# A change to a kernel

A Trainium2 kernel in Tile. Each change is traced through the code before it is run; then its result is given, and at the end why.

## The inputs

From the reference program:

~~~python
D_MODEL = 1024
BATCH = 1
SEQ = 512
DEPTH = 2
A_GROUPS = 8
A_GROUP_DIM = 64
A_WIDTH = A_GROUPS * A_GROUP_DIM
A_CHUNK = 128
B_HEADS = 8
B_HEAD_DIM = 64
B_WIDTH = B_HEADS * B_HEAD_DIM
B_BRANCHES = ((128, 1), (512, 4), (2048, 16))
B_BLOCK = 128
C_HEADS = 4
C_DK = 128
C_DV = 256
C_GATE_RANK = 16
C_TAU = 16.0
C_CHUNK = 64
D_FF = 2816
CONV_W = 3
EPS = 1e-6
NEG = -1e30
N_EVEN = (DEPTH + 1) // 2
N_ODD = DEPTH // 2
EVEN_IN = 2 * A_WIDTH + 3 * B_WIDTH
ODD_IN = 2 * C_HEADS * C_DK + 2 * C_HEADS * C_DV + C_GATE_RANK
N_HEADS_ATTN = 8
HEAD_DIM = 64
N_KV_GROUPS = 2
HEADS_PER_GROUP = N_HEADS_ATTN // N_KV_GROUPS
D_ATTN = N_HEADS_ATTN * HEAD_DIM
D_KV = N_KV_GROUPS * HEAD_DIM
D_CONV = D_MODEL - D_ATTN
CONV_WIDTH = 3
CMP_BLOCK = 32
CMP_STRIDE = 16
CMP_OVERLAP = CMP_BLOCK // CMP_STRIDE
CMP_HIDDEN = 256
SEL_BLOCK = 64
SEL_RATIO = SEL_BLOCK // CMP_STRIDE
N_SELECT = 16
WINDOW = 512
Q_BLOCK = 128
ROPE_THETA = 500000.0
ROPE_DIM = HEAD_DIM // 4
NEG_INF = -1e30
def setup_inputs(seed=0):
    out = dict(first_inputs(seed))
    for name, value in second_inputs(seed + 1).items():
        if name != "x":
            out[name + "_2"] = value
    return out
def setup_inputs(seed=0):
    import zlib
    import numpy as np
    out = dict(_drawn_inputs(seed))
    spreads = {}
    factors = {'ev_a_ln_b': 8.0,
     'ev_q_g': 5.195,
     'ev_k_g': 4.489,
     'ffn_conv_b': 4.357,
     'cmp_pe_k_2': 8.0,
     'cmp_pe_v_2': 2.941,
     'ffn2_norm_post_2': 2.714}
    for name, (base, spread) in spreads.items():
        noise = np.random.default_rng([zlib.crc32(name.encode()), seed]).standard_normal(out[name].shape)
        drawn = base * np.exp(spread * noise) if base else spread * noise
        out[name] = __import__('jax').numpy.asarray(drawn.astype(out[name].dtype))
    for name, factor in factors.items():
        out[name] = (out[name] * factor).astype(out[name].dtype)
    return out
~~~

## The kernel

This version passes the check below. Parts that the changes do not touch are left out, as marked.

~~~python
from contextlib import ExitStack
import heapq
import math
from itertools import chain
import concourse.bass as bass
import concourse.tile as tile
from concourse import mybir
F32 = mybir.dt.float32
F32R = mybir.dt.float32r
I32 = mybir.dt.int32
AF = mybir.ActivationFunctionType
ALU = mybir.AluOpType
AX = mybir.AxisListType
S = 512
D = 1024
NT = 4
KB = 8
# ... lines 18 to 20 left out
def rows(ap, n):
    return bass.AP(tensor=ap.tensor, offset=ap.offset, ap=[[0, 128], [1, n]])
HALF = [slice(0, 512), slice(512, 1024)]
def tok(t):
    return slice(t * 128, t * 128 + 128)
class Core:
    def __init__(self, ctx, tc):
# ... lines 28 to 31 left out
        self.arena = pool("arena", bufs=1)
        self.wraw = pool("wraw", bufs=2)
        self.wsp = pool("wsp", bufs=11)
        self.tmp = pool("tmp", bufs=2)
        self.tiny = pool("tiny", bufs=3)
        self.diag = pool("diag", bufs=3)
        self.psum = pool("psum", bufs=8, space=bass.MemoryType.PSUM)
# ... lines 39 to 45 stand in the diff
        heapq.heappush(self.queue, (self.clk + us, self.seq, tag, fn))
    def pop(self):
        fn = heapq.heappop(self.queue)[3]
        was, self.inside = self.inside, True
        fn()
        self.inside = was
    def tick(self):
        while not self.inside and self.queue and self.queue[0][0] <= self.clk:
            self.pop()
    def ensure(self, tag):
        while any(e[2] == tag for e in self.queue):
            self.pop()
    def flush(self):
        while self.queue:
            self.pop()
    def mm(self, out, a, b, start, stop, us=None, loose=False):
# ... lines 62 to 68 left out
    def tr(self, out, src):
        self.clk += 0.213
        self.nc.tensor.transpose(out, src, self.ident)
        self.tick()
    def mm3(self, out, a, b, start, stop):
        self.mm(out, a[0], b[0], start, False)
        self.mm(out, a[0], b[1], False, False)
        return self.mm(out, a[1], b[0], False, stop)
    def bank(self, shape=(128, 512)):
        return self.psum.tile(list(shape), F32, name="ps")
    def big(self, shape, dtype=F32, name="big"):
        return self.arena.tile(list(shape), dtype, name=name, tag="big", bufs=4)
    def mid(self, shape, dtype=F32, name="mid"):
        return self.arena.tile(list(shape), dtype, name=name, tag="mid", bufs=7)
    def small(self, n, name="sm"):
        return self.arena.tile([128, n], F32, name=name, tag="sm", bufs=1)
    def load(self, ap, shape):
        raw = self.wraw.tile(list(shape), F32, name="raw")
# ... lines 87 to 94 stand in the diff
        self.split_to(hi, lo, src)
        return hi, lo
    def rstd(self, ss, n, w, k=1.0):
        nc = self.nc
        r = self.tiny.tile([128, w], F32, name="rstd")
        nc.vector.tensor_scalar(r, ss, 1.0 / (n * k * k), EPS / (k * k), op0=ALU.mult, op1=ALU.add)
        nc.gpsimd.tensor_tensor(r, r, self.mhalf.to_broadcast([128, w]), op=ALU.pow)
        return r
    def new_xt(self):
        self.xh = self.big([128, KB, S], F32R, "xth")
# ... lines 105 to 115 stand in the diff
        nc = self.nc
        x = self.x[t]
        acc = acc or [self.bank() for _ in range(2)]
        xp = self.tmp.tile([128, D], F32, name="xn")
        ss = self.tiny.tile([128, 2], F32, name="ss2")
# ... lines 121 to 130 stand in the diff
                for j in range(4):
                    self.mm(ps[:, j], xp[:, tok(4 * b + j)], dg, True, True, us=0.213)
                put(t, b, ps)
        self.after(wait, pe, ("xt", t))
    def new_forms(self):
        self.sums = []
        self.raw4 = self.big([128, 4, 4, 256], F32, "raw4")
# ... lines 138 to 141 left out
    def put_forms(self, t, b, ps):
# ... lines 143 to 153 left out
        else:
# ... lines 155 to 163 left out
                nc.gpsimd.tensor_sub(q[1], q[1], q[3])
                form("s4", q[1])
            self.sums.append(sums)
    def need_x(self, *ts):
        for t in ts:
            self.ensure(("xt", t))
# ... lines 170 to 198 stand in the diff
        if tok_outer:
            for t in range(NT):
                self.need_x(t)
                ps = self.bank()
                for k in range(KB):
                    step(ps, t, k)
                    yield
                evac(t, ps)
        else:
            self.need_x(*range(NT))
            ps = [self.bank() for _ in range(NT)]
            for k in range(KB):
                for t in range(NT):
                    step(ps[t], t, k)
                    yield
            for t in range(NT):
                evac(t, ps[t])
    def proj_feat(self, w, c0, n, evac):
        self.need_x(*range(NT))
        raw = self.load(w[:, c0:c0 + n].rearrange("(k p) c -> p k c", p=128), (128, KB, n))
        w2 = [self.piece(raw[:, 4 * q:4 * q + 4]) for q in range(2)]
        ps = self.bank()
# ... lines 221 to 224 left out
    def ffn_weights(self, w, p):
        nc = self.nc
        raw = self.load(w[:, p * 256:p * 256 + 256].rearrange("(k p) c -> p k c", p=128), (128, KB, 256))
# ... lines 228 to 234 left out
        def rest():
# ... lines 236 to 238 left out
    def ffn(self, wg, wu, wd, finish, conv=None, late=4):
# ... lines 240 to 257 left out
        live, ahead = {}, 2
        def quad(d, j, e):
            return d[:, j].rearrange("p (a e c) -> p a e c", a=2, e=2)[:, :, e]
        def half(bank, e):
            return bank[:, 256 * e:256 * e + 256].rearrange("p (a c) -> p a c", a=2)
        def first(m):
            w, n, p = todo[m]
            r, b21, rest = self.ready.pop() if self.ready else self.ffn_weights(w, p)
# ... lines 266 to 289 left out
        def last(m):
            _, n, p = todo[m]
# ... lines 292 to 300 left out
                c = self.tmp.tile([128, 2, S], F32, name="xn")
# ... lines 302 to 325 left out
        jit = [self.mid([128, 2, 2, S], F32R, "jit") for _ in range(2)]
        def part(f):
            q = jit[f // 2 % 2][:, f % 2]
            self.split_to(q[:, 0], q[:, 1], h3[f // 8][:, f % 8])
            return q[:, 0], q[:, 1]
        self.outproj(wd, FB, part, late, finish)
    def stack_q(self, q2, t, pt):
        nc = self.nc
        for e in range(2):
# ... lines 335 to 341 stand in the diff
            n = max(256, (u.i + 1) * 128)
            ps = self.bank()
            self.mm(ps[:, :n], u.q, u.kh[:, :n], True, False)
            self.mm(ps[:, :n], u.q, u.kl[:, :n], False, True)
            s = srings[m % ns]
            nm = self.tiny.tile([128, 1], F32, name="nm")
            den = self.tiny.tile([128, 1], F32, name="den")
            m0 = 384 - 128 * u.i
            nc.vector.tensor_tensor_reduce(out=s[:, :n], in0=ps[:, :n], in1=mask8[:, m0:m0 + n], scale=-0.125,
                                           scalar=3e38, op0=ALU.add, op1=ALU.min, accum_out=nm)
            nc.scalar.activation(s[:, :n], s[:, :n], AF.Exp, bias=nm, scale=-1.0, accum_out=den)
            rec = self.tiny.tile([128, 1], F32, name="rec")
            nc.vector.reciprocal(rec, den)
            dg = self.diag.tile([128, 128], F32, name="dg")
            if u.gate is None:
                nc.gpsimd.tensor_scalar(dg, self.ident, rec, None, op0=ALU.mult)
            else:
                nc.gpsimd.tensor_scalar(dg, self.ident, rec, u.gate, op0=ALU.mult, op1=ALU.mult)
            return lambda: probs(m, u, s, dg)
        def probs(m, u, s, dg):
            pt = self.bank()
            for j in range(u.i + 1):
                self.mm(pt[:, tok(j)], s[:, tok(j)], dg, True, True, us=0.213)
            hi, lo = prings[m % np_]
# ... lines 366 to 368 left out
        def values(u, hi, lo):
            po = u.out()
            dst = po.tile[:64, tok(u.i)]
            with ExitStack() as st:
                if po.last is not None:
                    st.enter_context(self.tc.issue_after(po.last.ins))
                for j in range(u.i + 1):
                    vh, vl = u.v(j)
# ... lines 377 to 382 left out
        def turn():
            if s1:
                s2.append(s1.pop(0)())
            if len(s2) > 1 or not s1:
                s2.pop(0)()
            if fill is not None:
                fill(share)
        for m, u in enumerate(units):
            if u.before is not None:
                u.before()
# ... lines 393 to 400 stand in the diff
        self.fresh, self.mix, self.next_w = True, None, None
    def start(self):
        self.buf = self.k.big([128, 2, D], F32, "gains")
        for e, g in enumerate((self.post, self.pre)):
            if g is not None:
                self.k.nc.sync.dma_start(self.buf[:, e], rows(g, D))
    def __call__(self, t, acc):
        k, nc = self.k, self.k.nc
        x = k.x[t]
        if self.mix is not None:
            yc, rs = self.mix
# ... lines 412 to 417 left out
        else:
            post = self.buf[:, 0]
            sq = k.tmp.tile([128, D], F32, name="xn")
            ss = k.tiny.tile([128, 2], F32, name="ss2")
            for b in range(2):
                nc.scalar.activation(sq[:, HALF[b]], acc[b], AF.Square, scale=1 / (32 * self.scale),
                                     accum_out=ss[:, b:b + 1])
            nc.vector.tensor_mul(acc[0], acc[0], post[:, HALF[0]])
            r = k.inv(ss, EPS / self.scale ** 2)
            nc.vector.tensor_mul(acc[1], acc[1], post[:, HALF[1]])
            for b in range(2):
                nc.vector.scalar_tensor_tensor(x[:, HALF[b]], acc[b], r, x[:, HALF[b]], op0=ALU.mult, op1=ALU.add)
                if self.out is not None:
                    nc.sync.dma_start(self.out[tok(t), HALF[b]], x[:, HALF[b]])
        if self.out is None:
# ... lines 433 to 439 stand in the diff
        self.tile, self.last = tile, None
class Unit:
    def __init__(self, **k):
        self.gate = self.done = self.before = None
        self.start = self.stop = True
        self.__dict__.update(k)
def go(gen):
    for _ in gen:
        pass
def even_mixer(k, p, late, finish):
    nc, tc = k.nc, k.tc
    cst = k.mid([128, 1928], F32, "cst")
    cut = {}
    at = 0
    for n, w in (("ln_g", 512), ("ln_b", 512), ("q_g", 64), ("k_g", 64)):
        cut[n] = cst[:, at:at + w]
        nc.sync.dma_start(cut[n], rows(p[n], w))
        at += w
    for n, w in (("mask8", 640), ("low", 128), ("bsT", 8)):
        cut[n] = cst[:, at:at + w]
# ... lines 460 to 470 stand in the diff
        st = k.tiny.tile([128, 6], F32, name="st")
        mv = k.tiny.tile([128, 2], F32, name="mv")
        nc.vector.bn_stats(st, g)
        nc.vector.bn_aggr(mv, st)
        r = k.rstd(mv[:, 1:2], 1.0, 1)
        nc.vector.tensor_scalar(g, g, mv[:, 0:1], r, op0=ALU.subtract, op1=ALU.mult)
        nc.vector.tensor_mul(g, g, lg)
        nc.vector.tensor_add(g, g, lb)
        k.split_to(vnh[:, t], vnl[:, t], g)
    go(k.proj_tok(p["w_in"], 512, 512, ev_v, tok_outer=True))
    wsr = k.load(p["wsT"], (128, 8, 128))
    nc.vector.tensor_mul(wsr, wsr, low.unsqueeze(1).to_broadcast([128, 8, 128]))
    ws = [k.piece(wsr[:, 4 * q:4 * q + 4]) for q in range(2)]
    def chunk(f):
        ps = k.bank((128, 2, 4, 64))
        for e in range(2):
# ... lines 487 to 500 stand in the diff
    kn = k.mid([128, NT, 8, 64], F32, "kn")
    def qk_norm(ps, g, dst):
        p3 = ps.rearrange("p (h c) -> p h c", h=8)
        sq = k.tmp.tile([128, 512], F32, name="xn")
        nc.scalar.activation(sq, ps, AF.Square)
        ss = k.tiny.tile([128, 8], F32, name="ss8")
        nc.vector.reduce_sum(ss, sq.rearrange("p (h c) -> p h c", h=8), axis=AX.X)
        r = k.rstd(ss, 64, 8)
        nc.vector.tensor_mul(dst, p3, r.unsqueeze(2).to_broadcast([128, 8, 64]))
        nc.vector.tensor_mul(dst, dst, g.unsqueeze(1).to_broadcast([128, 8, 64]))
    def ev_q(t, ps):
        qn = k.tmp.tile([128, 8, 64], F32, name="xn")
        qk_norm(ps, gq, qn)
        def pe():
            pt = k.bank((128, 4, 128))
            for j in range(4):
                k.tr(pt[:, j], qn[:, 2 * j:2 * j + 2])
            k.stack_q(q2, t, pt)
# ... lines 519 to 533 stand in the diff
        def pe():
# ... lines 535 to 542 stand in the diff
        def out(po=po):
            if po.tile is None:
                po.tile = k.bank()
            return po
        def done(po=po, h=h):
# ... lines 548 to 554 stand in the diff
            if i == 0 and h < 7:
                u.before = lambda h=h: kf.update({h + 1: keys(h + 1)})
# ... lines 557 to 579 stand in the diff
    go(k.proj_tok(p["w_in"], 1024, 512, lambda t, ps: ev_v(t, ps, 0), tok_outer=True))
    b = k.mid([128, 4, S], F32, "b")
    la = k.mid([128, 4, S], F32, "la")
    ga = k.tmp.tile([16, S], F32, name="xn")
    def ev_ga(ps):
        nc.scalar.copy(ga, ps[:16])
        k.after(2, log_a, "ga")
    def log_a():
# ... lines 588 to 593 left out
        nc.scalar.activation(la, la, AF.Exp, scale=-1.0)
        nc.scalar.activation(la, la, AF.Ln, bias=1.0)
        nc.vector.tensor_sub(la, b, la)
        for h in range(4):
            for t in range(NT):
                nc.vector.tensor_tensor_scan(b[:, h, tok(t)], k.ones.to_broadcast([128, 128]), la[:, h, tok(t)], 0.0,
                                             op0=ALU.mult, op1=ALU.add)
    go(k.proj_feat(p["w_in"], 3072, 16, ev_ga))
    go(k.proj_tok(p["w_in"], 1536, 512, lambda t, ps: ev_v(t, ps, 512)))
# ... lines 603 to 726 stand in the diff
    c16 = k.const.tile([128, NT, 16], F32, name="c16")
    s16 = k.const.tile([128, NT, 16], F32, name="s16")
    pi = k.tmp.tile([128, NT], I32, name="xn")
    nc.sync.dma_start(pi, pos.rearrange("o (t p) -> p (o t)", p=128))
    wk = k.mid([128, 128], F32, "wk")
    pf, fr = wk[:, 0:NT], wk[:, 8:16]
    nc.vector.tensor_copy(pf, pi)
    nc.sync.dma_start(fr, rows(inv_freq, 8))
    ang, q, r = [wk[:, c:c + 32].rearrange("p (t f) -> p t f", t=NT) for c in (32, 64, 96)]
    nc.vector.tensor_mul(ang, pf.unsqueeze(2).to_broadcast([128, NT, 8]), fr.unsqueeze(1).to_broadcast([128, NT, 8]))
    big = 1.5 * 2.0 ** 23
    nc.vector.tensor_scalar(q, ang, 1.0 / (2 * math.pi), None, op0=ALU.mult)
    nc.vector.tensor_scalar(q, q, big, None, op0=ALU.add)
    nc.vector.tensor_scalar(q, q, -big, None, op0=ALU.add)
    rest, part = 2 * math.pi, ang
    for bits in (5, 13, 21, None):
# ... lines 743 to 745 left out
        part = r
# ... lines 747 to 755 left out
def hybrid_mixer(k, p, cs, late, finish):
    nc, tc = k.nc, k.tc
    w_in = p["w_in"]
    c16, s16 = cs
    cst = k.mid([128, 2048], F32, "cst")
    at = [0]
# ... lines 762 to 769 left out
    small = {}
    for n, sh in (("pe", (2, 16)), ("cw", (3, 4)), ("gn", (8,)), ("cm", (NT, NCMP)), ("rv", (1,)), ("causal", (640,))):
        small[n] = cell(*sh)
# ... lines 773 to 786 left out
    kk, vv = (kkt[:, 0], kkt[:, 1]), (vvt[:, 0], vvt[:, 1])
# ... lines 788 to 801 left out
    def keys(t, src, kind):
        kd = kds[count[0] % 4]
        count[0] += 1
        nc.scalar.copy(kd, src.rearrange("p (g c) -> p g c", g=2).unsqueeze(2).to_broadcast([128, 2, 2, 64]))
        rope(kd.rearrange("p g e c -> p (g e) c"), t, 4)
        def pe():
            ps = k.bank((128, 4, 128))
            for g in range(2):
                k.tr(ps[:, g], kd[:, g])
            k.split_to(kk[0][:, 2 * kind:2 * kind + 2, tok(t)], kk[1][:, 2 * kind:2 * kind + 2, tok(t)],
                       ps[:, :2])
        k.after(3, pe, ("kk", t))
    def ev_b(t, ps):
        cd = k.tmp.tile([128, 4, 2, 64], F32, name="xn")
        nc.scalar.copy(cd, ps[:, 0:256].rearrange("p (g c) -> p g c", g=4).unsqueeze(2).to_broadcast([128, 4, 2, 64]))
        def pe():
            pk = k.bank((128, 4, 128))
            for c in range(4):
                k.tr(pk[:, c], cd[:, c])
            c0 = t * 128
            nc.scalar.copy(k2[0:64, :, c0:c0 + 128], pk[0:64])
            e = 1 if t == 0 else 0
            nc.vector.tensor_copy(k2[64:128, :, c0 + e - 1:c0 + 127], pk[64:128, :, e:])
# ... lines 825 to 827 left out
    go(k.proj_tok(w_in, 512, 512, ev_b, tok_outer=True))
    flat = {}
    def flats(kind):
        f = k.tmp.tile([128, 16, 2, NCMP], F32, name="xn")
        for g in range(2):
            for u in range(2):
                src = k2[:, 2 * kind + g, 16 * u:496 + 16 * u].rearrange("p (n l e) -> p l n e", n=NCMP, l=8)
                nc.vector.tensor_add(f[:, 8 * u:8 * u + 8, g], src[:, :, :, 0],
                                     small["pe"][:, kind, 8 * u:8 * u + 8].unsqueeze(2).to_broadcast([128, 8, NCMP]))
        dst = k.mid([128, 16, 2, 2 * NCMP], F32R, "flat")
# ... lines 838 to 850 left out
    go(k.proj_tok(w_in, 1024, 280, ev_c, tok_outer=True))
    def ev_a(t, ps):
        rq = k.tmp.tile([128, 8, 64], F32, name="xn")
        nc.scalar.copy(rq, ps.rearrange("p (h c) -> p h c", h=8))
        def raw():
            pt = k.bank((128, 4, 128))
# ... lines 857 to 861 left out
        def turned():
            pt = k.bank((128, 4, 128))
            for j in range(4):
                k.tr(pt[:, j], rq[:, 2 * j:2 * j + 2])
            k.stack_q(q2, t, pt)
        k.after(1, raw, ("q", t))
    nc.gpsimd.memset(kc, 0.0)
    def hidden(kind, w1):
        ps = k.bank()
        for q in range(2):
            raw = k.load(w1[q * 1024:q * 1024 + 1024].rearrange("(l p) c -> p l c", p=128), (128, 8, 256))
# ... lines 873 to 880 left out
        h = k.tmp.tile([124, 256], F32, name="xn")
# ... lines 882 to 885 left out
        ps = k.bank((128, 2, 2, 62))
# ... lines 887 to 895 left out
        nc.scalar.activation(hu, hu, AF.Exp, scale=-2 * (2 / math.pi) ** 0.5)
# ... lines 897 to 901 left out
            hv = k.tmp.tile([128, 2, 2, 4, 32], F32, name="xn")
# ... lines 903 to 908 left out
        ps = k.bank((128, 2, NCMP))
# ... lines 910 to 921 left out
    def comp_scores(t):
        k.ensure(("q", t))
        ps = k.bank((128, 4, 128))
# ... lines 925 to 932 left out
        mx = k.tiny.tile([128, 8], F32, name="mx")
        nc.vector.reduce_max(mx, s3, axis=AX.X)
        nc.vector.tensor_sub(s3, s3, mx.unsqueeze(2).to_broadcast([128, 8, NCMP]))
        nc.scalar.activation(s3, s3, AF.Exp, scale=0.125)
# ... lines 937 to 943 left out
        def turn():
            ps = k.bank((128, 2, 128))
            for g in range(2):
                k.tr(ps[:, g], sc[:, 4 * g:4 * g + 4])
            nc.scalar.copy(pc[:, :, tok(t)], ps)
        k.after(6, turn, "pc")
    q2 = k.big([128, 8, S], F32R, "q2")
    qr = k.mid([128, 4, S], F32, "qr")
    go(k.proj_tok(w_in, 0, 512, ev_a, tok_outer=True))
    k.ensure("fl")
    def others():
        yield from hidden(0, p["w1_k"])
        yield from hidden(1, p["w1_v"])
        yield from conv_steps(k, p, small["cw"], small["gn"], w_in)
    rest = others()
    def fill(us):
        end = k.clk + us
        while k.clk < end:
            if next(rest, 0) is None:
                continue
            break
    p["sq"] = misc[:, 1536:2048]
    oT = k.mid([128, 4, S], F32, "oT")
    oq = misc[:, 1024:1536]
    pr = k.mid([128, 4, S], F32R, "pr")
    sr = k.mid([128, 4, S], F32, "sr")
    units, early = [], []
    for h in range(8):
# ... lines 972 to 977 left out
        def comp(ps, start, h=h, g=g):
            a = 32 * (h % 4)
            k.mm(ps[:64], vc[a:a + 32, g], pc[a:a + 32, g], start, True, us=0.86)
        def done(po=po, h=h, b=b, comp=comp):
            dst = oT[b:b + 64, h // 2]
# ... lines 983 to 999 left out
        for i in range(NT):
            for kind in range(2):
# ... lines 1002 to 1010 left out
                units.append(u)
    k.attend(units, causal, [sr[:, j] for j in range(4)], [(pr[:, 2 * j], pr[:, 2 * j + 1]) for j in range(2)],
             fill=fill, share=1.2)
    go(rest)
    k.flush()
    hs = k.big([128, 4, 2, S], F32R, "hs")
    ss = k.bank()
    for t in range(NT):
# ... lines 1019 to 1030 stand in the diff
    else:
        sq = k.tmp.tile([128, S], F32, name="xn")
        k.nc.scalar.activation(sq, src, AF.Square)
        k.nc.gpsimd.tensor_add(acc, acc, sq)
def conv_steps(k, p, cw, gn, w_in):
    nc = k.nc
    cv = k.mid([128, 4, S], F32, "cv")
    for f in range(4):
# ... lines 1039 to 1042 left out
        u = k.tmp.tile([128, S], F32, name="xn")
# ... lines 1044 to 1047 left out
        nc.scalar.activation(y, u, AF.Copy, scale=cw[:, 2, f:f + 1])
        for j in (1, 2):
            nc.vector.scalar_tensor_tensor(y[:, j:], u[:, :S - j], cw[:, 2 - j, f:f + 1], y[:, j:],
                                           op0=ALU.mult, op1=ALU.add)
        yield from k.proj_feat(w_in, 1304 + 128 * f, 128, lambda ps: ev(ps, "b"))
        nc.vector.tensor_mul(y, keep["b"], y)
        for e in ((), (0, 1), (2,), (3,))[f]:
            squares(k, p["sq"], cv[:, e], e == 0)
    yc = p["yc"] = k.big([128, NT, D], F32, "yc")
    hc = k.big([128, 4, 2, S], F32R, "hc")
    ws, rs = [], []
    for e in range(2):
# ... lines 1060 to 1066 stand in the diff
            k.mm(ss[:, t:t + 1], p["sq"][:, tok(t)], k.ones, True, True, us=0.06)
        rs.append(k.rstd(ss[:, 0:NT], 512, NT))
    k.after(3, norm, "cn")
    for t in range(NT):
        for b in range(2):
            ps = k.bank()
            for f in range(4):
                k.mm3(ps, (hc[:, f, 0, tok(t)], hc[:, f, 1, tok(t)]), ws[f][b], f == 0, f == 3)
# ... lines 1075 to 1098 stand in the diff
            if l % 2 == 0:
                p = {n: a["ev_" + n] for n in ("w_in", "ln_g", "ln_b", "wsT", "bsT", "q_g", "k_g", "w_out")}
                p.update(mask8=a["mask8"], low=a["low"])
                even_mixer(k, p, LATE, fin)
            else:
                p = {n: a["od_" + n] for n in ("w_in", "w_a2", "ba", "head_g", "w_out")}
                p.update(low=a["low"])
                gla_mixer(k, p, LATE, fin)
            pre = a["norm_mix_g"][l + 1] if l + 1 < DEPTH else a["ffn1_norm_pre_2"][0]
            fin = Finish(k, pre=pre, forms=l + 1 == DEPTH)
            if l + 1 == DEPTH:
                fin.next_w = a["ffn1_w_gate_2"][0]
            k.ffn(*[a["ffn_" + n][l] for n in FFN_N], fin, conv=a["ffn_conv"][l], late=LATE)
        cs = rope_tables(k, a["positions_2"], a["inv_freq"])
        for l in range(DEPTH):
            k.ffn(*[a[f"ffn1_{n}_2"][l] for n in FFN_N],
                  Finish(k, post=a["ffn1_norm_post_2"][l], scale=0.5, pre=a["mix_norm_pre_2"][l]), late=LATE)
            p = {n: a[m][l] for n, m in (("w_in", "w_in_2"), ("w1_k", "cmp_w1_k_2"), ("w2_k", "cmp_w2_k_2"),
                                         ("w1_v", "cmp_w1_v_2"), ("w2_v", "cmp_w2_v_2"), ("w_out", "w_out_2"),
                                         ("pe", "pe_2"), ("cw", "cw_2"), ("gn", "gn_2"))}
# ... lines 1119 to 1125 stand in the diff
            if not last:
                fin.next_w = a["ffn1_w_gate_2"][l + 1]
            k.ffn(*[a[f"ffn2_{n}_2"][l] for n in FFN_N], fin, late=LATE)
        k.flush()
def arrays(i):
    import numpy as np
    i = {n: np.asarray(v) for n, v in i.items()}
    a = {n: i[n] for n in ("norm_mix_g", "norm_ffn_g", "ffn_w_gate", "ffn_w_up", "ffn_w_down", "positions_2",
# ... lines 1134 to 1178 left out
~~~

## The check

Each version is built for the chip and then run in the instruction-level simulator with its race detector on. The run must end, and the outputs must be finite and agree with the reference within bounds. A version can fail by a data race, a semaphore race, a deadlock, NaN or inf, wrong values, a read of memory that it has not written, or a refusal by the build. The simulator fills memory that was never written with NaN and refuses most reads of bytes that still belong to an earlier tile. Tile gives a tile its slot at its first write; tiles of one tag take their slots in the order in which the code first writes them, while other ready work may be reordered; a deadlock over slots is found when the kernel is built.

## Change 1, to the kernel above

~~~diff
--- before.py
+++ after.py
@@ -39,7 +39,7 @@
         self.mhalf = self.const.tile([128, 1], F32, name="mhalf")
         self.nc.vector.memset(self.mhalf, -0.5)
         self.x = [self.res.tile([128, D], F32, name=f"x{t}") for t in range(NT)]
-        self.ready = []
+        self.ready, self.raws = [], []
         self.clk, self.seq, self.queue, self.inside = 0.0, 0, [], False
     def after(self, us, fn, tag=None):
         self.seq += 1
@@ -87,8 +87,9 @@
         self.nc.sync.dma_start(raw, ap)
         return raw
     def split_to(self, hi, lo, src):
-        self.nc.scalar.copy(hi, src)
+        r = self.nc.scalar.copy(hi, src)
         self.nc.vector.tensor_sub(lo, src, hi.bitcast(F32))
+        return r.ins
     def piece(self, src):
         hi = self.wsp.tile(list(src.shape), F32R, name="wh")
         lo = self.wsp.tile(list(src.shape), F32R, name="wl")
@@ -105,11 +106,11 @@
         self.xl = self.big([128, KB, S], F32R, "xtl")
     def put_x(self, t, b, ps):
         dst = (slice(None), slice(4 * b, 4 * b + 4), tok(t))
-        self.split_to(self.xh[dst], self.xl[dst], ps)
+        self.put = self.split_to(self.xh[dst], self.xl[dst], ps)
     def inv(self, ss, eps):
         nc = self.nc
         m = self.tiny.tile([128, 1], F32, name="rstd")
-        nc.vector.tensor_scalar(m, ss[:, 0:1], ss[:, 1:2], eps, op0=ALU.add, op1=ALU.add)
+        nc.gpsimd.tensor_scalar(m, ss[:, 0:1], ss[:, 1:2], eps, op0=ALU.add, op1=ALU.add)
         nc.gpsimd.tensor_tensor(m, m, self.mhalf, op=ALU.pow)
         return m
     def norm_in(self, t, g, wait, put, acc=None):
@@ -121,10 +122,10 @@
         for b in range(2):
             nc.scalar.activation(acc[b], x[:, HALF[b]], AF.Square, scale=1.0 / 32, accum_out=ss[:, b:b + 1])
         nc.gpsimd.tensor_mul(xp[:, HALF[0]], x[:, HALF[0]], g[:, HALF[0]])
-        nc.vector.tensor_mul(xp[:, HALF[1]], x[:, HALF[1]], g[:, HALF[1]])
+        self.normed = nc.vector.tensor_mul(xp[:, HALF[1]], x[:, HALF[1]], g[:, HALF[1]]).ins
         r = self.inv(ss, EPS)
         dg = self.diag.tile([128, 128], F32, name="dg")
-        self.normed = nc.vector.tensor_scalar(dg, self.ident, r, None, op0=ALU.mult).ins
+        nc.scalar.activation(dg, self.ident, AF.Copy, scale=r)
         def pe():
             for b in range(2):
                 ps = self.bank((128, 4, 128))
@@ -170,29 +171,33 @@
     def outproj(self, wd, n, part, late, finish, order=None):
         acc = [[self.bank() for _ in range(2)] for _ in range(NT)]
         hs, ws, raw = [], [], None
-        def step(t, k):
-            for b in range(2):
-                self.mm3(acc[t][b], (hs[k][0][:, tok(t)], hs[k][1][:, tok(t)]), ws[k][b], k == 0, k == n - 1)
+        def step(t, k, b):
+            self.mm3(acc[t][b], (hs[k][0][:, tok(t)], hs[k][1][:, tok(t)]), ws[k][b], k == 0, k == n - 1)
         for k in range(n):
             f = order[k] if order else k
             if k % 2 == 0:
                 raw = self.load(wd[f * 128:f * 128 + 256].rearrange("(k p) c -> p k c", p=128), (128, 2, D))
             ws.append([self.piece(raw[:, k % 2, HALF[b]]) for b in range(2)])
-            hs.append(part(f))
+            while len(hs) < min(n, k + 2):
+                hs.append(part(order[len(hs)] if order else len(hs)))
             if k < n - late:
                 for t in range(NT):
-                    step(t, k)
+                    for b in range(2):
+                        step(t, k, b)
         if finish.next_w is not None:
             self.ready.append(self.ffn_weights(finish.next_w, 0))
         finish.start()
         for t in range(NT):
-            for k in range(n - late, n):
-                step(t, k)
+            for b in range(2):
+                for k in range(n - late, n):
+                    step(t, k, b)
             finish(t, acc[t])
+    def load_rows(self, w, q, c0, n):
+        return self.load(w[q * 512:q * 512 + 512, c0:c0 + n].rearrange("(k p) c -> p k c", p=128), (128, 4, n))
     def proj_tok(self, w, c0, n, evac, tok_outer=False):
         ws = []
         for q in range(2):
-            raw = self.load(w[q * 512:q * 512 + 512, c0:c0 + n].rearrange("(k p) c -> p k c", p=128), (128, 4, n))
+            raw = self.raws.pop(0) if self.raws else self.load_rows(w, q, c0, n)
             ws += [self.piece(raw[:, r]) for r in range(4)]
         def step(ps, t, k):
             self.mm3(ps[:, :n], (self.xh[:, k, tok(t)], self.xl[:, k, tok(t)]), ws[k], k == 0, k == KB - 1)
@@ -335,7 +340,7 @@
             src = pt[e * 64:e * 64 + 64]
             nc.scalar.copy(q2[0:64, e::2, tok(t)], src)
             nc.vector.tensor_sub(q2[64:128, e::2, tok(t)], src, q2[0:64, e::2, tok(t)].bitcast(F32))
-    def attend(self, units, mask8, srings, prings, depth=3, fill=None, share=0.0):
+    def attend(self, units, mask8, srings, prings, depth=3, fill=None, share=0.0, lead=0.0):
         nc = self.nc
         ns, np_ = len(srings), len(prings)
         def scores(m, u):
@@ -393,8 +398,13 @@
             s1.append(scores(m, u))
             if len(s1) >= depth:
                 turn()
+            elif lead:
+                fill(lead)
         while s1 or s2:
             turn()
+def gained(k, hi, lo, src, g):
+    k.nc.scalar.activation(hi, src, AF.Copy, scale=g)
+    k.nc.vector.scalar_tensor_tensor(lo, src, g, hi.bitcast(F32), op0=ALU.mult, op1=ALU.subtract)
 class Finish:
     def __init__(self, k, post=None, scale=1.0, pre=None, out=None, forms=False):
         self.k, self.post, self.scale, self.pre, self.out, self.forms = k, post, scale, pre, out, forms
@@ -433,7 +443,7 @@
             if self.fresh:
                 (k.new_forms if self.forms else k.new_xt)()
                 self.fresh = False
-            k.norm_in(t, self.buf[:, 1], 6 if self.post is not None else 4,
+            k.norm_in(t, self.buf[:, 1], 7 if self.post is not None else 4,
                       k.put_forms if self.forms else k.put_x, acc)
 class Bank:
     def __init__(self, tile):
@@ -460,11 +470,9 @@
         nc.sync.dma_start(cut[n], p[n])
         at += w
     lg, lb, gq, gk, mask8, low, bs = (cut[n] for n in ("ln_g", "ln_b", "q_g", "k_g", "mask8", "low", "bsT"))
-    ug = k.mid([128, NT, 512], F32, "ug")
     vnh = k.mid([128, NT, 512], F32R, "vnh")
     vnl = k.mid([128, NT, 512], F32R, "vnl")
-    aT = k.mid([128, NT, 512], F32, "aT")
-    go(k.proj_tok(p["w_in"], 0, 512, lambda t, ps: nc.scalar.activation(ug[:, t], ps, AF.Gelu), tok_outer=True))
+    mx = k.mid([128, NT, 512], F32, "mx")
     def ev_v(t, ps):
         g = k.tmp.tile([128, 512], F32, name="xn")
         nc.scalar.activation(g, ps, AF.Gelu)
@@ -487,14 +495,7 @@
             g = 2 * f + e
             c = slice(g * 64, g * 64 + 64)
             k.mm3(ps[:, e], [w[:, g % 4] for w in ws[g // 4]], (vnh[:, :, c], vnl[:, :, c]), True, True)
-            nc.vector.scalar_tensor_tensor(ug[:, :, c], ps[:, e], bs[:, g:g + 1], ug[:, :, c],
-                                           op0=ALU.add, op1=ALU.mult)
-        def pe():
-            pt = k.bank()
-            for t in range(NT):
-                k.tr(pt[:, tok(t)], ug[:, t, tok(f)])
-            nc.scalar.copy(aT[:, f], pt)
-        k.after(3, pe, "a")
+            nc.vector.tensor_scalar(mx[:, :, c], ps[:, e], bs[:, g:g + 1], None, op0=ALU.add)
     for f in range(4):
         k.after(8 + 3 * f, lambda f=f: chunk(f), "a")
     q2 = k.big([128, 8, S], F32R, "q2")
@@ -519,15 +520,7 @@
         k.after(4, pe, "q")
     go(k.proj_tok(p["w_in"], 1024, 512, ev_q))
     go(k.proj_tok(p["w_in"], 1536, 512, lambda t, ps: qk_norm(ps, gk, kn[:, t])))
-    vhl = k.big([128, 2, NT, 512], F32R, "vhl")
-    vh, vl = vhl[:, 0], vhl[:, 1]
-    go(k.proj_tok(p["w_in"], 2048, 512, lambda t, ps: k.split_to(vh[:, t], vl[:, t], ps)))
-    k.flush()
-    oT = k.mid([128, NT, 512], F32, "oT")
-    khr = k.mid([128, NT, S], F32R, "khr")
-    klr = k.mid([128, NT, S], F32R, "klr")
-    srb = k.big([128, KB, S], F32, "srb")
-    prb = k.big([128, KB, S], F32R, "prb")
+    kk = k.mid([128, 2, 2, S], F32R, "kk")
     def keys(h):
         kd = k.tmp.tile([128, NT, 2, 64], F32, name="xn")
         nc.gpsimd.tensor_copy(kd, kn[:, :, h].unsqueeze(2).to_broadcast([128, NT, 2, 64]))
@@ -535,8 +528,17 @@
             pk = k.bank()
             for t in range(NT):
                 k.tr(pk[:, tok(t)], kd[:, t])
-            k.split_to(khr[:, h % 4], klr[:, h % 4], pk)
+            k.split_to(kk[:, h % 2, 0], kk[:, h % 2, 1], pk)
         return pe
+    k.after(4, lambda: k.after(3, keys(0), "k0"), "k0")
+    vhl = k.big([128, 2, NT, 512], F32R, "vhl")
+    vh, vl = vhl[:, 0], vhl[:, 1]
+    go(k.proj_tok(p["w_in"], 2048, 512, lambda t, ps: k.split_to(vh[:, t], vl[:, t], ps)))
+    k.flush()
+    oT = k.mid([128, NT, 512], F32, "oT")
+    ug = k.mid([128, NT, 512], F32, "ug")
+    sr = k.mid([128, 4, S], F32, "sr")
+    pr = k.mid([128, 4, S], F32R, "pr")
     units, kf = [], {}
     for h in range(8):
         po = Bank(None)
@@ -548,7 +550,7 @@
             b = (h % 2) * 64
             nc.scalar.copy(oT[b:b + 64, h // 2], po.tile[:64])
         for i in range(NT):
-            u = Unit(q=q2[:, h, tok(i)], kh=khr[:, h % 4], kl=klr[:, h % 4], i=i, out=out,
+            u = Unit(q=q2[:, h, tok(i)], kh=kk[:, h % 2, 0], kl=kk[:, h % 2, 1], i=i, out=out,
                      v=lambda j, h=h: (vh[:, j, h * 64:h * 64 + 64], vl[:, j, h * 64:h * 64 + 64]))
             if i == 3:
                 u.done = done
@@ -557,23 +559,52 @@
             if i == 2 and h < 7:
                 u.before = lambda h=h: kf[h + 1]()
             units.append(u)
-    keys(0)()
-    k.attend(units, mask8, [srb[:, j] for j in range(8)], [(prb[:, j], prb[:, 4 + j]) for j in range(4)])
+    ha = []
+    def mixed():
+        nc.scalar.activation(ug, ug, AF.Gelu)
+        for t in range(NT):
+            nc.vector.tensor_mul(mx[:, t], mx[:, t], ug[:, t])
+        ha.append(k.big([128, 8, S], F32R, "ha"))
+        for f in range(4):
+            k.after(6 + 2 * f, lambda f=f: turned(f), "mx")
+    def turned(f):
+        pt = k.bank()
+        for t in range(NT):
+            k.tr(pt[:, tok(t)], mx[:, t, tok(f)])
+        k.split_to(ha[0][:, f], ha[0][:, 4 + f], pt)
+    def others():
+        yield from k.proj_tok(p["w_in"], 0, 512, lambda t, ps: nc.scalar.copy(ug[:, t], ps), tok_outer=True)
+        k.after(1, mixed, "mx")
+    rest = others()
+    owed = [0.0]
+    def fill(us):
+        owed[0] += us
+        while owed[0] > 0:
+            at = k.clk
+            if next(rest, 0) is not None:
+                break
+            owed[0] -= k.clk - at
+    k.attend(units, mask8, [sr[:, j] for j in range(4)], [(pr[:, 2 * j], pr[:, 2 * j + 1]) for j in range(2)],
+             fill=fill, share=0.5, lead=1.0)
+    go(rest)
+    k.flush()
     hs = k.big([128, 8, S], F32R, "hs")
     def part(f):
-        hh, hl = hs[:, f % 4], hs[:, 4 + f % 4]
-        k.split_to(hh, hl, aT[:, f] if f < 4 else oT[:, f - 4])
+        if f < 4:
+            return ha[0][:, f], ha[0][:, 4 + f]
+        hh, hl = hs[:, f - 4], hs[:, f]
+        k.split_to(hh, hl, oT[:, f - 4])
         return hh, hl
-    k.outproj(p["w_out"], 8, part, late, finish)
+    k.outproj(p["w_out"], 8, part, late, finish, order=[4, 5, 0, 1, 2, 3, 6, 7])
 def gla_mixer(k, p, late, finish):
     nc, tc = k.nc, k.tc
     SC = 128 ** -0.5
     v = k.big([128, NT, D], F32, "v")
     wa = k.tmp.tile([16, 512], F32, name="xn")
     nc.sync.dma_start(wa, p["w_a2"])
-    sm = k.small(4 + 16)
+    sm = k.small(4 + 48)
     bat = sm[:, 0:4]
-    dec = sm[:, 4:20].rearrange("p (h t) -> p h t", h=4)
+    dec, half, rest = [sm[:, c:c + 16].rearrange("p (h t) -> p h t", h=4) for c in (4, 20, 36)]
     nc.sync.dma_start(bat, p["ba"])
     def ev_v(t, ps, c):
         nc.scalar.copy(v[:, t, c:c + 512], ps)
@@ -603,124 +634,143 @@
     k.ensure("ga")
     qt = k.mid([128, 4, S], F32, "qt")
     kt = k.mid([128, 4, S], F32, "kt")
-    ks = k.mid([128, 4, S], F32, "ks")
-    qsh = k.mid([128, 4, S], F32R, "qsh")
-    qsl = k.mid([128, 4, S], F32R, "qsl")
     e = {}
     def exps(h):
         bh = b[:, h].rearrange("p (t c) -> p t c", t=NT)
         d = k.tmp.tile([128, NT, 128], F32, name="xn")
         d2 = k.tmp.tile([128, NT, 128], F32, name="xn")
+        mid, end = bh[:, :, 63], bh[:, :, 127]
         nc.vector.tensor_sub(d, bh, bh[:, :, 63:64].to_broadcast([128, NT, 128]))
         nc.scalar.activation(d2, d, AF.Exp, scale=-1.0 / 16)
+        nc.scalar.activation(rest[:, h], d[:, :, 127], AF.Exp, scale=1.0 / 16)
         nc.scalar.activation(d, d, AF.Exp, scale=1.0 / 16)
-        f = la[:, h].rearrange("p (t c) -> p t c", t=NT)
-        nc.vector.tensor_sub(f, bh, bh[:, :, 127:128].to_broadcast([128, NT, 128]))
-        nc.scalar.activation(f, f, AF.Exp, scale=-1.0 / 16)
-        nc.scalar.activation(bh, bh, AF.Exp, scale=1.0 / 16)
-        nc.gpsimd.tensor_copy(dec[:, h], bh[:, :, 127])
-        return d, d2, f, bh
+        nc.scalar.activation(half[:, h], mid, AF.Exp, scale=1.0 / 16)
+        nc.scalar.activation(dec[:, h], end, AF.Exp, scale=1.0 / 16)
+        return d, d2
     def ev_q(ps, h):
-        d, d2, f, bh = e[h]
-        p3 = ps.rearrange("p (t c) -> p t c", t=NT)
-        q3 = qt[:, h].rearrange("p (t c) -> p t c", t=NT)
-        nc.vector.scalar_tensor_tensor(q3, p3, SC, d, op0=ALU.mult, op1=ALU.mult)
-        nc.vector.scalar_tensor_tensor(bh, p3, SC, bh, op0=ALU.mult, op1=ALU.mult)
-        k.split_to(qsh[:, h], qsl[:, h], b[:, h])
+        nc.vector.scalar_tensor_tensor(qt[:, h].rearrange("p (t c) -> p t c", t=NT),
+                                       ps.rearrange("p (t c) -> p t c", t=NT), SC, e[h][0],
+                                       op0=ALU.mult, op1=ALU.mult)
     def ev_k(ps, h):
-        d, d2, f, bh = e[h]
-        p3 = ps.rearrange("p (t c) -> p t c", t=NT)
-        nc.vector.tensor_mul(kt[:, h].rearrange("p (t c) -> p t c", t=NT), p3, d2)
-        nc.vector.tensor_mul(ks[:, h].rearrange("p (t c) -> p t c", t=NT), p3, f)
+        nc.vector.tensor_mul(kt[:, h].rearrange("p (t c) -> p t c", t=NT),
+                             ps.rearrange("p (t c) -> p t c", t=NT), e[h][1])
     for h in range(4):
         e[h] = exps(h)
         go(k.proj_feat(p["w_in"], tok(h).start, 128, lambda ps: ev_q(ps, h)))
         go(k.proj_feat(p["w_in"], 512 + tok(h).start, 128, lambda ps: ev_k(ps, h)))
     rr = k.big([128, 2, NT, 512], F32, "r")
     r = [rr[:, c] for c in range(2)]
-    for c in range(2):
-        go(k.proj_tok(p["w_in"], 2048 + 512 * c, 512, lambda t, ps: nc.scalar.activation(r[c][:, t], ps, AF.Silu)))
-    k.flush()
-    H = k.big([128, KB * S], F32R, "H")
-    L = k.big([128, KB * S], F32R, "L")
-    stb = k.mid([128, 1408], F32, "st")
+    vq = k.mid([128, 2048], F32R, "vq")
+    vh, qs = vq[:, 0:1024], (vq[:, 1024:1536], vq[:, 1536:2048])
+    kb = k.mid([128, 2048], F32R, "kp")
+    kp, vl = kb[:, 0:1024].rearrange("p (e c) -> p e c", e=2), kb[:, 1024:2048]
+    sp = k.mid([128, 2, 2, 512], F32R, "sp")
+    state = k.mid([128, 2, 1024], F32R, "state")
+    stb = k.mid([128, 1920], F32, "st")
+    am = stb[:, 1408:1920].rearrange("p (h c) -> p h c", h=4)
+    nc.gpsimd.memset(am, 0.0)
     st, hg, low = stb[:, 0:1024].rearrange("p (h c) -> p h c", h=4), stb[:, 1024:1280], stb[:, 1280:1408]
     nc.sync.dma_start(hg, rows(p["head_g"], 256))
     nc.sync.dma_start(low, p["low"])
-    cut = lambda c, n: (H[:, c:c + n], L[:, c:c + n])
+    def cols(z, h, n):
+        return z[0][:, n * h:n * h + n], z[1][:, n * h:n * h + n]
     def scores(t):
         ps = k.bank((128, 4, 128))
         for h in range(4):
             k.mm(ps[:, h], kt[:, h, tok(t)], qt[:, h, tok(t)], True, True, us=0.22)
-        am = k.tmp.tile([128, 4, 128], F32, name="xn")
-        nc.gpsimd.memset(am, 0.0)
         nc.vector.copy_predicated(am, low.bitcast(I32).unsqueeze(1).to_broadcast([128, 4, 128]), ps)
-        k.split_to(*[a.rearrange("p (h c) -> p h c", h=4) for a in cut(3072 + 512 * (t % 2), 512)], am)
+        k.split_to(sp[:, t % 2, 0], sp[:, t % 2, 1], am.rearrange("p h c -> p (h c)"))
+        if t:
+            for h in range(4):
+                gained(k, qs[0][:, tok(h)], qs[1][:, tok(h)], qt[:, h, tok(t)], half[:, h, t:t + 1])
     def keys(t):
-        ps = k.bank()
+        kx = k.tmp.tile([128, 4, 128], F32, name="xn")
         for h in range(4):
-            k.tr(ps[:, tok(h)], ks[:, h, tok(t)])
-        k.split_to(*cut(1024 + 512 * (t % 2), 512), ps)
+            nc.scalar.activation(kx[:, h], kt[:, h, tok(t)], AF.Copy, scale=rest[:, h, t:t + 1])
+        def pe():
+            ps = k.bank()
+            for h in range(4):
+                k.tr(ps[:, tok(h)], kx[:, h])
+            k.split_to(kp[:, 0], kp[:, 1], ps)
+        k.after(1.5, pe, ("keys", t))
     def vals(t):
-        k.split_to(*cut(0, 1024), v[:, t])
+        k.split_to(vh, vl, v[:, t])
     def update(t):
+        k.ensure(("keys", t))
         for g in range(2):
             ps = k.bank((128, 2, 256))
             for h in (2 * g, 2 * g + 1):
-                c = 1024 + 512 * (t % 2) + 128 * h
-                k.mm3(ps[:, h - 2 * g], cut(c, 128), cut(256 * h, 256), True, True)
+                k.mm3(ps[:, h - 2 * g], cols((kp[:, 0], kp[:, 1]), h, 128), cols((vh, vl), h, 256), True, True)
                 if t == 0:
                     nc.vector.tensor_copy(st[:, h], ps[:, h - 2 * g])
                 else:
                     nc.vector.scalar_tensor_tensor(st[:, h], st[:, h], dec[:, h, t:t + 1], ps[:, h - 2 * g],
                                                    op0=ALU.mult, op1=ALU.add)
+        k.split_to(state[:, 0], state[:, 1], stb[:, 0:1024])
     def outs(t):
         for g in range(2):
             ps = k.bank((128, 2, 256))
             for h in (2 * g, 2 * g + 1):
                 o = ps[:, h - 2 * g]
-                c = 3072 + 512 * (t % 2) + 128 * h
-                k.mm3(o, cut(c, 128), cut(256 * h, 256), True, t == 0)
+                k.mm3(o, cols((sp[:, t % 2, 0], sp[:, t % 2, 1]), h, 128), cols((vh, vl), h, 256), True, t == 0)
                 if t:
-                    k.mm3(o, (qsh[:, h, tok(t)], qsl[:, h, tok(t)]), cut(2048 + 256 * h, 256), False, True)
+                    k.mm3(o, cols(qs, h, 128), cols((state[:, 0], state[:, 1]), h, 256), False, True)
             y = k.tmp.tile([128, 2, 256], F32, name="xn")
             ss = k.tiny.tile([128, 2], F32, name="ss2")
             for e in range(2):
                 nc.scalar.activation(y[:, e], ps[:, e], AF.Square, accum_out=ss[:, e:e + 1])
             rs = k.rstd(ss, 256, 2)
             rt = r[g][:, t].rearrange("p (e c) -> p e c", e=2)
+            z = y if (g, t) in half_done else rt
             for e in range(2):
-                nc.vector.scalar_tensor_tensor(y[:, e], ps[:, e], rs[:, e:e + 1], hg,
+                nc.vector.scalar_tensor_tensor(z[:, e], ps[:, e], rs[:, e:e + 1], hg,
                                                op0=ALU.mult, op1=ALU.mult)
+            if z is y:
+                nc.vector.tensor_mul(rt, rt, y)
+            half_done.add((g, t))
+    half_done, whole, oT = set(), [], []
+    def stage(t):
+        outs(t)
+        if t < NT - 1:
+            update(t)
+            vals(t + 1)
+            k.after(1, lambda: begin(t + 1), "begin")
+            k.after(9.5, lambda: stage(t + 1), "stage")
+        else:
+            oT.extend([k.mid([128, 4, S], F32R, "o" + n) for n in "hhll"])
+            while whole:
+                k.after(1, whole.pop(0), "turn")
+    def begin(t):
+        scores(t)
+        if t < NT - 1:
+            keys(t)
+    def ev_r(t, ps, c):
+        rt = r[c][:, t]
+        if (c, t) in half_done:
+            y = k.tmp.tile([128, 512], F32, name="xn")
+            nc.scalar.activation(y, ps, AF.Silu)
             nc.vector.tensor_mul(rt, rt, y)
-    out = {}
+        else:
+            nc.scalar.activation(rt, ps, AF.Silu)
+        half_done.add((c, t))
+        if c:
+            if oT:
+                k.after(2, lambda: turn(t), "turn")
+            else:
+                whole.append(lambda: turn(t))
     def turn(t):
-        if not out:
-            oh = k.big([128, KB, S], F32R, "oh")
-            out["h"] = [oh[:, 0:4], oh[:, 4:8]]
-            out["l"] = k.big([128, KB, S], F32R, "ol")
         for g in range(2):
             ps = k.bank((128, 4, 128))
             for j in range(4):
                 k.tr(ps[:, j], r[g][:, t, tok(j)])
-            k.split_to(out["h"][g][:, :, tok(t)], out["l"][:, 4 * g:4 * g + 4, tok(t)], ps)
-    scores(0)
-    keys(0)
+            k.split_to(oT[g][:, :, tok(t)], oT[2 + g][:, :, tok(t)], ps)
+    begin(0)
     vals(0)
-    for t in range(NT):
-        if t + 1 < NT:
-            scores(t + 1)
-            if t + 1 < NT - 1:
-                keys(t + 1)
-        outs(t)
-        if t < NT - 1:
-            update(t)
-            k.split_to(*cut(2048, 1024), stb[:, 0:1024])
-            vals(t + 1)
-        if t == NT - 1:
-            for j in range(NT):
-                turn(j)
-    k.outproj(p["w_out"], 8, lambda f: (out["h"][f // 4][:, f % 4], out["l"][:, f]), late, finish)
+    k.after(3, lambda: stage(0), "stage")
+    for c in range(2):
+        go(k.proj_tok(p["w_in"], 2048 + 512 * c, 512, lambda t, ps: ev_r(t, ps, c), tok_outer=True))
+    k.flush()
+    k.outproj(p["w_out"], 8, lambda f: (oT[f // 4][:, f % 4], oT[2 + f // 4][:, f % 4]), late, finish)
 NCMP = 31
 def rope_tables(k, pos, inv_freq):
     nc = k.nc
@@ -1019,12 +1069,9 @@
         k.mm(ss[:, t:t + 1], oq[:, tok(t)], k.ones, True, True, us=0.06)
     finish.mix = p["yc"], k.rstd(ss[:, 0:NT], 512, NT)
     def part(f):
-        gained(k, hs[:, f], oT[:, f], small["gn"][:, f:f + 1])
+        gained(k, hs[:, f, 0], hs[:, f, 1], oT[:, f], small["gn"][:, f:f + 1])
         return hs[:, f, 0], hs[:, f, 1]
     k.outproj(p["w_out"], 4, part, late, finish)
-def gained(k, dst, src, g):
-    k.nc.scalar.activation(dst[:, 0], src, AF.Copy, scale=g)
-    k.nc.vector.scalar_tensor_tensor(dst[:, 1], src, g, dst[:, 0].bitcast(F32), op0=ALU.mult, op1=ALU.subtract)
 def squares(k, acc, src, first):
     if first:
         k.nc.scalar.activation(acc, src, AF.Square)
@@ -1060,7 +1107,7 @@
         raw = k.load(p["w_out"][512 + 256 * e:768 + 256 * e].rearrange("(k p) c -> p k c", p=128), (128, 2, D))
         ws += [[k.piece(raw[:, j, HALF[b]]) for b in range(2)] for j in range(2)]
     for f in range(4):
-        gained(k, hc[:, f], cv[:, f], gn[:, 4 + f:5 + f])
+        gained(k, hc[:, f, 0], hc[:, f, 1], cv[:, f], gn[:, 4 + f:5 + f])
     def norm():
         ss = k.bank()
         for t in range(NT):
@@ -1075,24 +1122,34 @@
                 yield
             k.ensure("cn")
             nc.scalar.activation(yc[:, t, HALF[b]], ps, AF.Copy, scale=rs[0][:, t:t + 1])
-LATE = 4
+LATE = 3
 DEPTH = 2
 FFN_N = ("w_gate", "w_up", "w_down")
 def program(tc, a, out):
     with ExitStack() as ctx:
         k = Core(ctx, tc)
         nc = tc.nc
-        for t in range(NT):
-            nc.sync.dma_start(k.x[t], a["x"][t * 128:t * 128 + 128])
+        load_x = lambda t: nc.sync.dma_start(k.x[t], a["x"][t * 128:t * 128 + 128])
+        load_x(0)
         k.ident = k.const.tile([128, 128], F32, name="ident")
         nc.sync.dma_start(k.ident, a["ident"])
+        g = k.mid([128, D], F32, "g0")
+        nc.sync.dma_start(g, rows(a["norm_mix_g"][0], D))
+        for q in range(2):
+            k.raws.append(k.load_rows(a["ev_w_in"], q, 512, 512))
+            load_x(1 + q)
+        load_x(3)
         k.ones = k.const.tile([128, 1], F32, name="ones")
         nc.vector.memset(k.ones, 1.0)
-        g = k.mid([128, D], F32, "g0")
-        nc.sync.dma_start(g, rows(a["norm_mix_g"][0], D))
         k.new_xt()
-        for t in range(NT):
-            k.norm_in(t, g, 0, k.put_x)
+        def begin(t):
+            def put(_, b, ps):
+                k.put_x(t, b, ps)
+                if b and t < NT - 1:
+                    with tc.issue_after(k.put):
+                        begin(t + 1)
+            k.norm_in(t, g, 4 if t else 0, put)
+        begin(0)
         for l in range(DEPTH):
             fin = Finish(k, pre=a["norm_ffn_g"][l], forms=True)
             fin.next_w = a["ffn_w_gate"][l]
@@ -1119,7 +1176,7 @@
             p.update(cm=a["cm"], rv=a["rv"], causal=a["causal"])
             fin = Finish(k, post=a["mix_norm_post_2"][l], pre=a["ffn2_norm_pre_2"][l], forms=True)
             fin.next_w = a["ffn2_w_gate_2"][l]
-            hybrid_mixer(k, p, cs, LATE, fin)
+            hybrid_mixer(k, p, cs, 4, fin)
             last = l + 1 == DEPTH
             fin = Finish(k, post=a["ffn2_norm_post_2"][l], scale=0.5, out=out if last else None,
                          pre=None if last else a["ffn1_norm_pre_2"][l + 1], forms=True)
~~~

### Trace

1. The diff in order, no judgement.
- `Core`: `raws` list. `split_to` returns the ScalarE instruction; `put_x` stores it in `k.put`.
- `inv`: first op moves to GpSimd. `norm_in`: `dg` made by ScalarE; `normed` is now the VectorE multiply.
- `outproj`: `part` runs one ahead, late loop goes `b` outside `k`; `LATE` 4→3 (hybrid keeps 4). `load_rows` and `raws` feed `proj_tok`.
- `attend`: `lead`. `gained` takes `hi, lo`. Wait 6→7 in `Finish`.
- Even mixer: `mx` replaces `aT`; `ug` is projected inside attention; `kk`, `sr`, `pr` replace `khr`, `klr`, `srb`, `prb`; `ha` is new (tags mid, 7 slots; big, 4 slots).
- GLA: `half`, `rest`, `vq`, `kp`, `sp`, `state`, `am`, four `oT` tiles, stages on the queue.
- `program`: loads reordered, `begin` chains the norms under `issue_after`.

2. Prologue. `k.raws` receives rows q=0,1 of `ev_w_in` at columns 512..1023. The first `proj_tok` after it is `go(k.proj_tok(p["w_in"], 512, 512, ev_v, tok_outer=True))`, since the projection of columns 0..511 moved later. Both entries match and are popped there; later calls see an empty list. Two raw tiles fit `wraw` bufs=2.

3. Does `need_x` find every norm? `begin(0)` queues ("xt",0). Its `pe` calls `put` at b=1, which calls `begin(1)` and queues ("xt",1), and so on. `need_x(0)` pops the first, so ("xt",1) exists before `need_x(1)`. The projection is token-outer, so the chain is never skipped. `k.put` is the b=1 copy on ScalarE; the edge points from it to later squares, so no cycle forms.

4. Operand legality. `inv` on GpSimd reads `ss` and writes `m`, both SBUF (`tiny`). `nc.scalar.activation(dg, self.ident, AF.Copy, scale=r)` takes a [128,1] scale, a form that the Trainium skill's ScalarE page allows. `mx` is written by VectorE from one PSUM operand plus a pointer scalar. All legal.

5. `outproj` look-ahead against the `jit` ring of four in `ffn`. Part f sits at f mod 4. At iteration k, part(k+1) overwrites part k-3. With `late` 3 and n=22 (2816/128), steps up to 18 run in the main loop. At k=20, part 21 overwrites 17, whose step ran at k=17. The late ones 19, 20, 21 stay in separate places. With n=4, late=4 every part has its own slice. The even order [4,5,0,1,2,3,6,7] indexes `hs` by position and weights by `f`, consistently.

6. Even mixer, mid slots. First writes: g0, cst, vnh, vnl, mx, kn, kk, then sr, pr, oT, ug. During attention cst (mask8), mx, kn, kk, sr, pr, oT and ug are eight tiles for seven slots. Is this a deadlock? g0, vnh and vnl are free by then, so sr, pr and the next one get slots and the last must wait. Which is last decides.

7. Order of oT and ug. `values(3)` and `done` run in the turn at m=6, before that turn's fill. Fill up to then is 2×1.0 + 4×0.5 = 4.0 us. The default cost in `mm` is left out; 512 columns at 2.4 GHz are 0.213 us, so a step of `mm3` is 0.64 us and seven steps have run. The first `ug` copy needs the ninth `next`, after 5.12 us, which is m=8. So oT takes the free slot and ug waits.

8. What frees a slot for ug? kn's last reader is `keys(7)`, traced at h=6, i=0, m=24. Nothing that leads there reads ug: `keys(h+1)` reads kn, and scores read q2 and kk. Meanwhile the unevacuated projection banks are held: t=0 from m=8, t=1 from 10.24 us (m=18), and t=2 accumulating. That is three of eight; five remain for a score bank, a `pt`, a `po` and a `pk`. Each of these is emptied without ug. oT precedes ug, so `po` banks are not held. Other ready work may pass the blocked copy, so kn is released and ug proceeds. The slots close with a stall, not a cycle.

9. Big slots there: xh, xl, q2, vhl fill four. `ha` is first written in `turned`, after the last ug projection step, when xh and xl are done. `hs` follows in the other. q2 and vhl leave room for `gains` and `raw4`.

10. Rings in even attention. `probs(m+1)` precedes `values(m)`, so two `pr` pairs suffice; four `sr` rows cover depth 3. `kk[:, h % 2]` for h+1 replaces h-1, all of whose scores are traced before unit h,0. `keys(0)` is queued after kn is complete and finished by `flush`. `fill` breaks when the generator ends; `go(rest)` and `flush` then run `mixed` and all four `turned`.

11. Even values. `mx` = spatial product plus `bs`, times Gelu(u), the same expression as before. The Gelu over all of `ug` is queued only after the t=3 evacuation, so no unwritten part is read.

12. GLA algebra. `qt` = q·SC·exp((b-b63)/16); times `half` = exp(b63/16) gives the old `qs`. `kt`·`rest` gives k·exp((b127-b)/16), the old `ks`. `rest` reads `d` before the in-place exponential. `small(52)` holds slices 4..51. `am` keeps zeros outside the mask, because `copy_predicated` writes only where `low` is set.

13. GLA single buffers. In `stage(t)`: `outs(t)`, `update(t)`, `vals(t+1)`, then `begin(t+1)` queued. `qs`, `kp`, `vh` and `state` are each overwritten only after the trace of their readers; `update` has `ensure(("keys", t))`. For t=0 neither `qs` nor `state` is read. `state` is wholly written, since update(0) covers all four heads of `st`.

14. GLA gating, both orders. If `outs` comes first, it writes `rt` and `ev_r` multiplies; otherwise `ev_r` writes and `outs` multiplies through `y`. `turn(t)` fires only after c=1 evacuation and after `outs(3)` created `oT`. Every t is covered by `whole` or by the direct call.

15. GLA slots. mid: b, la, qt, kt, then stb, vq, kp, sp, state; b and la are dead after `exps(3)`, leaving seven. The four `oT` tiles are first written after `outs(3)`, when those die. big: xh, xl, v, rr are four. Both close.

16. PSUM groups in `outs`: head h finishes its start..stop chain before the next start in that bank, so the cleared bits that the Trainium skill's PSUM page describes lose no partial sum.

17. `gained` callers pass `hs[:, f, 0]`, `hs[:, f, 1]`, the `hc` pair and, in `gla_mixer`, `qs[0][:, tok(h)]`, `qs[1][:, tok(h)]`; shapes agree.

18. Weighing: no step reached a failure. The riskiest access is the first write of `ug`, with eight mid tiles wanted for seven slots. It is closed by `u.before = lambda h=h: kf.update({h + 1: keys(h + 1)})`, whose last call frees kn without needing ug. The remaining doubt is the left-out `mm` cost, which fixes the order in step 7. A pass is forecast.

Verdict before the run: it passes the check (chance of passing: 77 in 100).

### Result

The version passed the check.

## Why change 1 passed

A near version deadlocked:

~~~text
DeadlockException: Deadlock detected!
Tile sm_6236 (needed by I-6237, InstDMACopy from kernel.py::597) is waiting for a slot of tag 'sm' (without tag= or offset=, a tile's tag is its name) of pool 'arena' (bufs=1); all of that tag's slots are held by sm_2417.
Tile ps_2050 (needed by I-2051, InstMatmult from kernel.py::71) is waiting for a slot of tag 'ps' (without tag= or offset=, a tile's tag is its name) of pool 'psum' (bufs=8); all of that tag's slots are held by ps_1996, ps_1997, ps_1998, ps_1999, ps_2000, ps_2001, ps_2002, ps_2003.
[cut]
~~~

From that version to this one (the hunks that bear on the fault; 9 others are left out):

~~~diff
--- before.py
+++ after.py
@@ -557,31 +560,39 @@
                 u.before = lambda h=h: kf[h + 1]()
             units.append(u)
-    keys(0)()
+    ha = []
     def mixed():
         nc.scalar.activation(ug, ug, AF.Gelu)
         for t in range(NT):
             nc.vector.tensor_mul(mx[:, t], mx[:, t], ug[:, t])
+        ha.append(k.big([128, 8, S], F32R, "ha"))
+        for f in range(4):
+            k.after(6 + 2 * f, lambda f=f: turned(f), "mx")
+    def turned(f):
+        pt = k.bank()
+        for t in range(NT):
+            k.tr(pt[:, tok(t)], mx[:, t, tok(f)])
+        k.split_to(ha[0][:, f], ha[0][:, 4 + f], pt)
     def others():
         yield from k.proj_tok(p["w_in"], 0, 512, lambda t, ps: nc.scalar.copy(ug[:, t], ps), tok_outer=True)
         k.after(1, mixed, "mx")
     rest = others()
+    owed = [0.0]
     def fill(us):
-        end = k.clk + us
-        while k.clk < end and next(rest, 0) is None:
-            pass
+        owed[0] += us
+        while owed[0] > 0:
+            at = k.clk
+            if next(rest, 0) is not None:
+                break
+            owed[0] -= k.clk - at
     k.attend(units, mask8, [sr[:, j] for j in range(4)], [(pr[:, 2 * j], pr[:, 2 * j + 1]) for j in range(2)],
-             fill=fill, share=0.7)
+             fill=fill, share=0.5, lead=1.0)
     go(rest)
     k.flush()
     hs = k.big([128, 8, S], F32R, "hs")
     def part(f):
-        hh, hl = hs[:, f % 4], hs[:, 4 + f % 4]
         if f < 4:
-            pt = k.bank()
-            for t in range(NT):
-                k.tr(pt[:, tok(t)], mx[:, t, tok(f)])
-            k.split_to(hh, hl, pt)
-        else:
-            k.split_to(hh, hl, oT[:, f - 4])
+            return ha[0][:, f], ha[0][:, 4 + f]
+        hh, hl = hs[:, f - 4], hs[:, f]
+        k.split_to(hh, hl, oT[:, f - 4])
         return hh, hl
     k.outproj(p["w_out"], 8, part, late, finish, order=[4, 5, 0, 1, 2, 3, 6, 7])
~~~

The place that breaks most easily is `outproj` in the even mixer. `acc = [[self.bank() for _ in range(2)] for _ in range(NT)]` asks for eight banks. The steps for k=0 write all eight, and they are read only by `finish(t, acc[t])`, after all eight parts. PSUM has `bufs=8`, so no part called after the k=0 steps may need a bank of its own.

In the passing version `part(f)` for `f < 4` only returns slices of `ha[0]`. The transposes, four for each f, are in `turned`, which `k.flush()` runs before `outproj`. Parts 4 to 7 only split `oT`.

The near version had `pt = k.bank()` and `k.tr` inside `part`. With `order=[4, 5, 0, 1, 2, 3, 6, 7]`, position 2 is the first such part, and k=1 calls it, after the k=0 steps have taken the eight banks. The message fits: ps_2050, needed by I-2051 from kernel.py::71 (the transpose in `tr`), waits while ps_1996 to ps_2003, eight consecutive names, hold all slots. The sm_6236 wait is likely a consequence; the printed text does not show its link.

The rule, a tag's slots against what must be live at once, comes from the code and the message. Tile stops at build, so nothing reaches a chip.

The trace in hindsight. The deciding fact is only touched in step 10, "`go(rest)` and `flush` then run `mixed` and all four `turned`"; the trace never says that `outproj` then holds all eight banks. Step 5 went through `outproj` for rings and order but not for banks, and step 8 counted banks only during attention.

No step's conclusion is false; step 14 has one slip, since `oT` is created by `stage(3)`, right after its call of `outs(3)`, and not by `outs(3)`. Recounted: 4.0 us of fill before the m=6 turn's fill, first `ug` copy at m=8, last `kn` read at m=24, eight mid tiles for seven slots. Steps 7 and 8 rest on the left-out default cost in `mm`. The pass settles that the `ug` wait in steps 6 to 8 is no deadlock.

To carry over. When a change moves work into or out of a callback run while an accumulation holds every PSUM bank, check whether that callback asks for a bank before the first one is released.
